# A change to a kernel

A Trainium2 kernel in Tile. Each change is traced through the code before it is run; then its result is given, and at the end why.

## The inputs

From the reference program:

~~~python
D_MODEL = 1024
BATCH = 1
SEQ = 1024
DEPTH = 2
DEC_BATCH = 8
DEC_SEQ = 4
PAST_LEN = 8192
PAGE_SIZE = 128
N_A_LAYERS = DEPTH // 2
N_B_LAYERS = DEPTH - N_A_LAYERS
GROUP_SIZE = 16
N_GROUPS = D_MODEL // GROUP_SIZE
STATE_N = 64
HEAD_DIM = 64
N_HEADS = D_MODEL // HEAD_DIM
N_KV_HEADS = 4
Q_PER_KV = N_HEADS // N_KV_HEADS
WINDOW = 128
D_FF = 4 * D_MODEL
EPS = 1e-6
DT_MIN = 1e-3
DT_MAX = 1e-1
F32 = jnp.float32
kernel_name = "yoco_s5_swa_sink_decoder_step"
_drawn_inputs = setup_inputs
def setup_inputs(seed: int = 0) -> dict:
    key = jax.random.key(seed)
    ks = jax.random.split(key, 32)
    def nrm(k, shape, scale):
        return jax.random.normal(k, shape, F32) * scale
    n_idx = jnp.arange(STATE_N, dtype=F32)
    a_shape = (N_A_LAYERS, N_GROUPS, STATE_N)
    return {
        "x_prompt": nrm(ks[0], (BATCH, SEQ, D_MODEL), 1.0),
        "x_sample": nrm(ks[1], (DEC_BATCH, DEC_SEQ, D_MODEL), 1.0),
        "state_ssm_re": nrm(ks[2], (N_A_LAYERS, DEC_BATCH, N_GROUPS, STATE_N), 0.5),
        "state_ssm_im": nrm(ks[3], (N_A_LAYERS, DEC_BATCH, N_GROUPS, STATE_N), 0.5),
        "cache_k": nrm(ks[4], (DEC_BATCH, WINDOW, N_KV_HEADS, HEAD_DIM), 1.0),
        "cache_v": nrm(ks[5], (DEC_BATCH, WINDOW, N_KV_HEADS, HEAD_DIM), 1.0),
        "norm_mix": 1.0 + nrm(ks[6], (DEPTH, D_MODEL), 0.02),
        "norm_ffn": 1.0 + nrm(ks[7], (DEPTH, D_MODEL), 0.02),
        "ssm_a_re": -0.5 + nrm(ks[8], a_shape, 0.01),
        "ssm_a_im": math.pi * n_idx + nrm(ks[9], a_shape, 0.01),
        "ssm_log_dt": jax.random.uniform(ks[10], (N_A_LAYERS, N_GROUPS), F32,
                                         minval=math.log(DT_MIN), maxval=math.log(DT_MAX)),
        "ssm_b_re": nrm(ks[11], (N_A_LAYERS, N_GROUPS, STATE_N, GROUP_SIZE), (2 * GROUP_SIZE) ** -0.5),
        "ssm_b_im": nrm(ks[12], (N_A_LAYERS, N_GROUPS, STATE_N, GROUP_SIZE), (2 * GROUP_SIZE) ** -0.5),
        "ssm_c_re": nrm(ks[13], (N_A_LAYERS, N_GROUPS, GROUP_SIZE, STATE_N), (2 * STATE_N) ** -0.5),
        "ssm_c_im": nrm(ks[14], (N_A_LAYERS, N_GROUPS, GROUP_SIZE, STATE_N), (2 * STATE_N) ** -0.5),
        "ssm_d": nrm(ks[15], (N_A_LAYERS, D_MODEL), 0.5),
        "ssm_w_glu": nrm(ks[16], (N_A_LAYERS, D_MODEL, 2 * D_MODEL), D_MODEL ** -0.5),
        "kv_norm": 1.0 + nrm(ks[17], (D_MODEL,), 0.02),
        "w_kv": nrm(ks[18], (D_MODEL, 2 * N_KV_HEADS * HEAD_DIM), D_MODEL ** -0.5),
        "k_norm": 1.0 + nrm(ks[19], (HEAD_DIM,), 0.02),
        "w_q": nrm(ks[20], (N_B_LAYERS, D_MODEL, N_HEADS * HEAD_DIM), D_MODEL ** -0.5),
        "q_norm": 1.0 + nrm(ks[21], (N_B_LAYERS, HEAD_DIM), 0.02),
        "attn_sinks": nrm(ks[22], (N_B_LAYERS, N_HEADS), 0.5),
        "w_o": nrm(ks[23], (N_B_LAYERS, N_HEADS * HEAD_DIM, D_MODEL), (N_HEADS * HEAD_DIM) ** -0.5),
        "w_up": nrm(ks[24], (DEPTH, D_MODEL, D_FF), D_MODEL ** -0.5),
        "w_down": nrm(ks[25], (DEPTH, D_FF, D_MODEL), D_FF ** -0.5),
    }
def setup_inputs(seed=0):
    import zlib
    import numpy as np
    out = dict(_drawn_inputs(seed))
    spreads = {}
    factors = {'ssm_a_re': 14.255, 'kv_norm': 2.865, 'k_norm': 2.827, 'q_norm': 8.0, 'attn_sinks': 8.0}
    for name, (base, spread) in spreads.items():
        noise = np.random.default_rng([zlib.crc32(name.encode()), seed]).standard_normal(out[name].shape)
        drawn = base * np.exp(spread * noise) if base else spread * noise
        out[name] = __import__('jax').numpy.asarray(drawn.astype(out[name].dtype))
    for name, factor in factors.items():
        out[name] = (out[name] * factor).astype(out[name].dtype)
    return out
~~~

## The kernel

This version passes the check below. Parts that the changes do not touch are left out, as marked.

~~~python
import math
from contextlib import ExitStack
import numpy as np
from concourse import mybir
import concourse.bass as bass
F=mybir.dt.float32; R=mybir.dt.float32r; I32=mybir.dt.int32
AF=mybir.ActivationFunctionType; OP=mybir.AluOpType
P=128; D=1024; NT=1056; NB=352; NH=528; KT=8; DFF=4096; EPS=1e-6
G=64; LC=8; NCH=128
SLOT=2176
TOK=[128*j for j in range(8)]+[NT-P]
NEG=-1e30
# ... lines 13 to 39 left out
    return dict(cst=c,nd=nd,ns=ns,sel=sel)
class Core:
    def __init__(self, ctx, tc, I, consts):
# ... lines 43 to 59 left out
        self.ex=g.tile([P,1216],F,name="ex"); self.ex2=g.tile([P,256],F,name="ex2")
# ... lines 61 to 70 left out
        self.rtok=self.sm(9)
        self.wi=0; self.wfree=None
    def psum(self, **tags):
        self.pools.close()
        self.pp={t:self.pools.enter_context(self.tc.tile_pool(name="ps_"+t,bufs=n,space=bass.MemoryType.PSUM,reuse_waits="tile")) for t,n in tags.items()}
# ... lines 76 to 79 left out
    def slot(self, i, dt=F, shape=(P,SLOT)):
        return self.g.tile(list(shape),dt,name=f"S{i}",tag=f"S{i}")
    def wt(self, i, dt=F, shape=(P,1024)):
        return self.g.tile(list(shape),dt,name=f"W{i}",tag=f"W{i}")
# ... lines 84 to 87 left out
        self.rbc=self.rt[:,0:NT]; self.tqa=self.rt[:,NT:2464]
# ... lines 89 to 91 left out
    def load(self, i, ap, kt, m):
        t=self.wt(i,F,(P,kt,m))
        self.nc.sync.dma_start(t,ap)
        return t
    def split(self, i, raw, gam=None, eng=None):
        nc=self.nc; kt,m=raw.shape[1],raw.shape[2]
        hi=self.wt(3+i,R,(P,kt,m)); lo=self.wt(6+i,R,(P,kt,m))
# ... lines 99 to 107 left out
    def prep(self, jobs):
        raws={}; ws={}; wid={}; lru=[0,1,2]
        at={}
        for i,j in enumerate(jobs):
            if j.get('w') is None: continue
            c=j.get('wid',lru[0]); lru.remove(c); lru.append(c); wid[i]=c
            at.setdefault(i-j.get('la',3),[]).append((0,i))
            at.setdefault(i-j.get('sa',2),[]).append((1,i))
        def loads(k):
            for o,i in at.get(k,[]):
                if o==0: raws[i]=self.load(wid[i],*jobs[i]['w'])
        def splits(k):
            for o,i in at.get(k,[]):
                if o==1: ws[i]=self.split(wid[i],raws.pop(i),jobs[i].get('gam'),jobs[i].get('eng'))
        return jobs,ws,loads,splits
    def run(self, st):
        jobs,ws,loads,splits=st
        prev=None
        for i,j in enumerate(jobs):
            loads(i)
            if 'pre' in j: j['pre']()
            if prev is not None: prev()
            if 'mid' in j: j['mid']()
            splits(i)
            prev=j['mm'](ws.pop(i,None))
        if prev is not None: prev()
    def acc_tile(self):
        return [self.bank("acc") for _ in range(3)]
    late=()
    def mm_tile(self, ps, hi, lo, c0, X, start=True, stop=True, mid=None, kts=None, K=None):
        nc=self.nc; K=K or len(X)
        for k in (kts if kts is not None else range(K)):
            if self.late and k: self.late.pop(0)()
            if len(self.late)>4: self.late.pop(0)()
            if mid is not None: mid(k)
            x=X[k]
            for part,w in ((0,hi),(1,hi),(0,lo)):
                wk=w[:,k,c0:c0+P]
                for nb in range(3):
                    nc.tensor.matmul(ps[nb][:,:NB],wk,x[:,part,nb*NB:(nb+1)*NB],
                        start=start and k==0 and part==0 and w is hi, stop=stop and k==K-1 and w is lo)
    def mm_last(self, ps, hi, lo, c0, X):
        for nb in range(3):
            for k,x in enumerate(X):
                if self.late and k: self.late.pop(0)()
                for part,w in ((0,hi),(1,hi),(0,lo)):
                    self.nc.tensor.matmul(ps[nb][:,:NB],w[:,k,c0:c0+P],x[:,part,nb*NB:(nb+1)*NB],start=k==0 and part==0 and w is hi,stop=k==len(X)-1 and w is lo)
    def nb(self,ap,i): return ap[:,i*NB:(i+1)*NB]
# ... lines 156 to 161 left out
    def xpart(self, x, t, gam, p, eng=None):
        nc=self.nc
        if gam is None:
            if p==0: nc.scalar.copy(t[:,0,:],x)
            else: (eng or nc.vector).tensor_tensor(t[:,1,:],x,t[:,0,:].bitcast(F),op=OP.subtract)
        else:
            if p==0: nc.scalar.mul(t[:,0,:],x,gam)
            else: nc.vector.scalar_tensor_tensor(t[:,1,:],x,gam,t[:,0,:].bitcast(F),op0=OP.mult,op1=OP.subtract)
    def xsq(self, x, first, tmp=None):
        nc=self.nc; tmp=self.sqx if tmp is None else tmp
        if first: nc.scalar.square(self.acc,x)
        else:
            nc.scalar.square(tmp,x)
            nc.vector.tensor_tensor(self.acc,self.acc,tmp,op=OP.add)
    def rms_tok(self):
        nc=self.nc
        ps=self.bank()
        for j in range(9):
            nc.tensor.matmul(ps[:,j:j+1],self.acc[:,TOK[j]:TOK[j]+P],self.ones,start=True,stop=True)
        r=self.rtok
        nc.vector.tensor_scalar(r,ps[:,:9],1.0/D,EPS,op0=OP.mult,op1=OP.add)
        nc.gpsimd.tensor_tensor(r,r,self.mhalf[:,:9],op=OP.pow)
        return r
    def bcast_tok(self, r, dst):
        nc=self.nc
        for j0,n in ((0,4),(4,4),(8,1)):
            ps=self.bank()
            for j in range(j0,j0+n):
                nc.tensor.transpose(ps[:,(j-j0)*P:(j-j0+1)*P],r[:,j:j+1].to_broadcast([P,P]),self.ident)
            if n>1: nc.scalar.copy(dst[:,j0*P:(j0+n)*P],ps)
            else: nc.scalar.copy(dst[:,1024:1056],ps[:,96:128])
    def mlp(self, w_up, w_down, X, H, final, first_mid=None):
        nc=self.nc; jobs=[]; kr=3 if first_mid else 1
        hs={}; first=[]
        free=list(H)
        def up(i):
            def mm(w):
                ps=self.acc_tile()
                def mid(k):
                    if i==0 and first_mid: first_mid(k)
                    if i==1 and k==kr: self.rms_tok()
                    if i==1 and k==kr+3: self.bcast_tok(self.rtok,self.rbc)
                self.mm_tile(ps,w[0],w[1],0,X,mid=mid)
                def evac():
                    c=free.pop(0); s=self.hl(c); hs[i]=(c,s)
                    for nb in range(3):
                        sl=slice(nb*NB,(nb+1)*NB)
                        t=self.tmp(); q=self.tmp()
                        nc.vector.scalar_tensor_tensor(t,ps[nb][:,:NB],0.0,self.rbc[:,sl],op0=OP.max,op1=OP.mult)
                        nc.scalar.square(s[:,0,sl],t)
                        nc.gpsimd.tensor_tensor(q,t,t,op=OP.mult)
                        nc.vector.tensor_tensor(s[:,1,sl],q,s[:,0,sl].bitcast(F),op=OP.subtract)
                if i==0:
                    first.append(evac); return None
                if i==1: first.pop()()
                return evac
            return dict(w=(w_up[:,i*P:(i+1)*P].rearrange("(k p) m -> p k m",p=P),8,P),mm=mm)
        def down(e,mp):
            def mm(w):
                Hs=[hs[4*e+k][1] for k in range(4)]
                pss=[self.acc_tile(),self.acc_tile()]
                def ev(j):
                    m=2*mp+j
                    for nb in range(3):
                        xn=self.nb(self.x[m],nb)
                        nc.vector.tensor_tensor(xn,xn,pss[j][nb][:,:NB],op=OP.add)
                    if e==7: final(m)
                if e==7 and mp==0:
                    for j in range(2): self.mm_tile(pss[j],w[0],w[1],j*P,Hs,kts=range(3))
                    for j in range(2): self.mm_tile(pss[j],w[0],w[1],j*P,Hs,kts=range(3,4))
                    ev(0)
                else:
                    self.mm_tile(pss[0],w[0],w[1],0,Hs)
                    ev(0)
                    (self.mm_last if e==7 and mp==3 else self.mm_tile)(pss[1],w[0],w[1],P,Hs)
                if mp==3:
                    for k in range(4): free.append(hs.pop(4*e+k)[0])
                return lambda: ev(1)
            return dict(w=(w_down[e*512:(e+1)*512,mp*256:(mp+1)*256].rearrange("(k p) m -> p k m",p=P),4,256),mm=mm)
        for e in range(8):
            for i in range(4*e+(1 if e else 0),min(4*e+5,32)): jobs.append(up(i))
            for mp in range(4): jobs.append(down(e,mp))
        return jobs
    def s_ops(self, gam, xd):
        nc=self.nc; V=nc.vector; A=nc.scalar; mult,add,sub=OP.mult,OP.add,OP.subtract
        op=[{} for _ in range(4)]; Z=lambda:None
        lo=lambda m: self.x[m][:,0:NH]; up=lambda m: self.x[m][:,NH:NT]
        d=self.ex[:,0:NH]; g1=self.ex[:,NH:2*NH]
# ... lines 250 to 298 stand in the diff
        op,ready,free,late=sops
        hd=self.dp.tile([32,P,NT],F,name="hd")
        wv=w_up.rearrange("(j a k) m -> a k j m",a=2,k=P)
        raw={}; sets={}; S={}
        EV=(7,9,0,2); OD=(1,3,5,4)
        def load(p):
# ... lines 305 to 315 stand in the diff
            if n=='1': src=a11
            if n=='2': src=a12
            if n=='4': src=a22
            if n=='5': src=Z.s[0]
            if n=='6': src=Z.s[1]; V.tensor_tensor(src,a11,Z.s[0],op=OP.subtract)
            if n=='7': src=Z.s[2]; V.tensor_tensor(src,a21,a11,op=OP.subtract)
            if n=='3': src=Z.s[3]; V.tensor_tensor(src,a12,Z.s[1],op=OP.add)
            A.copy(w[:,0],src)
            V.tensor_tensor(w[:,1],src,w[:,0].bitcast(F),op=OP.subtract)
            sets[p,n]=w
        def prod(p,n,js,bank,start,stop,mid=None):
            w=sets[p,n]
            for j in js:
                if mid: mid(j)
                o=op[j][n]
                for part,q in ((0,0),(1,0),(0,1)):
                    for h in range(2):
                        T.matmul(bank[:,h,0:264],w[:,q,j,:],o[:,part,264*h:264*h+264],start=start and j==js[0] and part==0 and q==0,stop=stop and j==js[-1] and q==1,skip_group_check=True)
        v2=lambda ap: ap.rearrange("p (h n) -> p h n",h=2)
        ns=[0,0]
        def tot(a,bank):
            s=self.tqa[:,NH*(ns[0]%2):NH*(ns[0]%2)+NH]; ns[0]+=1
            V.tensor_tensor(v2(s),v2(a),bank[:,:,0:264],op=OP.add); return s
        def emit(s,p,i,h):
            V.scalar_tensor_tensor(s,s,0.0,self.rbc[:,NH*h:NH*h+NH],op0=OP.max,op1=OP.mult)
# ... lines 341 to 346 stand in the diff
            def slot(n):
                def mm(_):
                    if n=='1':
                        b['A']=self.pp["A"].tile([P,2,512],F,name="b_A",tag="b_A")
                        prod(p,'1',range(4),b['A'],True,True)
                        return lambda: A.copy(v2(c1),b['A'][:,:,0:264])
                    if n=='2':
                        prod(p,'2',range(4),q('2'),True,True)
                        return lambda: emit(tot(c1,b['2']),p,0,0)
                    if n=='2a': prod(p,'2',range(3),q('2'),True,True)
                    if n=='2b':
# ... lines 358 to 403 stand in the diff
            return [dict(mm=slot(n),mid=mid(i)) for i,n in enumerate(ORD)]
        hs={}
        def hload(e):
            hs[e]=[self.hl(i) for i in (OD if e%2 else EV)]
            for k in range(4): nc.sync.dma_start(hs[e][k][:,1,:].bitcast(F),hd[4*e+k])
        def xload(m):
            self.x[m]=self.g.tile([P,NT],F,name=f"x{m}",tag=f"x{m}"); nc.sync.dma_start(self.x[m],xd[m])
        def hsplit(e,k):
            t=hs[e][k]; r=t[:,1,:].bitcast(F)
            A.copy(t[:,0,:],r); V.tensor_tensor(t[:,1,:],r,t[:,0,:].bitcast(F),op=OP.subtract)
# ... lines 414 to 419 stand in the diff
                        xn=self.nb(self.x[m],nb)
                        V.tensor_tensor(xn,xn,pss[j][nb][:,:NB],op=OP.add)
                    if e==7: final(m)
                self.mm_tile(pss[0],w[0],w[1],0,hs[e])
                ev(0)
                (self.mm_last if e==7 and mp==3 else self.mm_tile)(pss[1],w[0],w[1],P,hs[e])
# ... lines 426 to 441 stand in the diff
        S=self.Ss=[self.slot(i) for i in range(13)]; W=[self.wt(i) for i in range(9)]; X=self.x; ident=self.ident
        mult,add,sub=OP.mult,OP.add,OP.subtract
        x_t=[s[:,0:2048].rearrange("p (r d) -> p r d",r=2) for s in S[9:13]]
        def pc(t,a,n): return t[:,a:a+n]
        v3=lambda ap,g: ap.rearrange("p (g n) -> p g n",g=g)
        E_=[pc(S[i],0,1024).rearrange("p (c g k) -> p c g k",c=2,g=4) for i in (0,1)]
        U_=[v3(pc(S[i],1024,1152),8) for i in (0,1)]
        PT_=[v3(pc(S[i],0,1024),8) for i in (2,3)]
# ... lines 450 to 454 left out
        zs=v3(pc(S[7],1024,512),4)
# ... lines 456 to 467 left out
        ex=self.ex
        ap9=pc(ex,0,576).rearrange("p (c g t) -> p c g t",c=2,g=32)
        Shi=pc(ex,576,512).rearrange("p (c b g) -> p c b g",c=2,b=8)
        Hf=pc(ex,1088,64).rearrange("p (c g) -> p c g",c=2)
        rho8=pc(ex,1152,32); rp=pc(ex,1184,8); Dg=pc(ex,1192,8); ssq=pc(ex,1200,9)
# ... lines 473 to 527 left out
        are=pc(pr,0,32); aim=pc(pr,32,32); ldt=pc(pr,64,32); dt=pc(pr,96,32)
# ... lines 529 to 533 left out
        pg=self.bank()
        T.matmul(pg,self.selg,g2,start=True,stop=True)
        MAG=12582912.0
        def vexp(dst,src,n,t):
            k=t[:,0:n]; r=t[:,n:2*n]; q=t[:,2*n:3*n]; kf=t[:,3*n:4*n]; ki=kf.bitcast(I32)
            cf=[1/5040.,1/720.,1/120.,1/24.,1/6.,0.5,1.0]
            stt=V.scalar_tensor_tensor; ts=V.tensor_scalar
            return [lambda: ts(r,src,88.0,-87.0,op0=OP.min,op1=OP.max),
                lambda: ts(k,r,1.4426950408889634,MAG,op0=mult,op1=add),
                lambda: ts(k,k,MAG,None,op0=sub),
                lambda: stt(r,k,-0.693359375,r,op0=mult,op1=add),
                lambda: stt(r,k,2.12194440e-4,r,op0=mult,op1=add),
                lambda: ts(k,k,127.0,None,op0=add),
                lambda: ts(q,r,cf[0],None,op0=mult),
                lambda: V.tensor_copy(ki,k)]+[lambda c=c: stt(q,q,c,r,op0=add,op1=mult) for c in cf[1:2]]+[
                lambda: ts(ki,ki,23,None,op0=OP.logical_shift_left)]+[lambda c=c: stt(q,q,c,r,op0=add,op1=mult) for c in cf[2:]]+[
                lambda: stt(dst,q,1.0,kf,op0=add,op1=mult)]
# ... lines 551 to 556 left out
        ts,stt=V.tensor_scalar,V.scalar_tensor_tensor
        w1,w2,w3,w4,nr=[pc(pr,576+32*i,32) for i in range(5)]
        A1=[lambda: ts(th[:,1,:],th[:,0,:],8.0,None,op0=mult),
# ... lines 560 to 563 left out
            lambda: ts(kk,kk,MAG,None,op0=sub)]
        A1+=[lambda c=c,src=src: stt(rr,kk,-c,src,op0=mult,op1=add) for c,src in ((c1,thf),(c2,rr),(c3,rr))]
        A1+=[lambda: ts(rr,rr,3.1415925,-3.1415925,op0=OP.min,op1=OP.max),
            lambda: stt(ra,rr,-1.0,rr,op0=mult,op1=OP.max),
# ... lines 568 to 577 left out
        A.activation(pc(W[6],256,256),ra,AF.Sin,scale=-1.0,bias=self.halfpi)
# ... lines 579 to 599 left out
        for c,src in ((0,cn),(1,sn)):
            PL.tensor_copy(B16[:,c,:,1],src[:,1,:]); PL.tensor_copy(A8[:,c,:,1],src[:,5,:])
        pt=[pt0,pt1]
        for lo,j in ((2,2),(4,3),(8,4)): grow(PL,B16,lo,lo,sd(j),pt)
# ... lines 604 to 606 left out
        V.tensor_tensor(w3,ab[1],aim,op=mult)
        V.tensor_tensor(w2,nr,are,op=mult)
        V.tensor_tensor(w4,ab[1],are,op=mult)
        V.tensor_tensor(nr,nr,aim,op=mult)
        V.tensor_tensor(w2,w2,w3,op=add)
        V.tensor_tensor(w4,w4,nr,op=sub)
# ... lines 613 to 620 left out
        for lo,n,s in ((2,1,1),(3,2,2),(5,4,4)):
# ... lines 622 to 678 left out
        def s1_e(ft,eng=PL,t=None):
            gs=gsl(ft); t=[a[:,0:448].rearrange("p (g t e) -> p g t e",g=4,t=7) for a in t or pt]
            E=E_[ft%2]
# ... lines 682 to 684 left out
        def s1_q(ft):
# ... lines 686 to 692 left out
            t0,t1=[sp[ft-1][:,c,:].rearrange("p (g t e) -> p g t e",g=4,t=8) for c in range(2)]
# ... lines 694 to 750 left out
        def s2_rot(ft,part):
            E=E_[ft%2]; Er,Ei=E[:,0],E[:,1]; tt=V.tensor_tensor
            t0,t1=[t[:,0:512].rearrange("p (g k) -> p g k",g=4) for t in (dt0,dt1)]
            s=sp[ft]; Sr,Si=[s[:,c].rearrange("p (g k) -> p g k",g=4) for c in range(2)]
            if part:
# ... lines 756 to 762 left out
                tt(Hr,Hr,Sr,op=sub); tt(Hi,Hi,Si,op=add)
                return
            tt(t0,Si,Ei,op=mult); tt(t1,Sr,Ei,op=mult)
            tt(Sr,Sr,Er,op=mult); tt(Si,Si,Er,op=mult)
            tt(Sr,Sr,t0,op=add); tt(Si,Si,t1,op=sub)
# ... lines 768 to 770 left out
        def s3_y(ft,mid):
            A.copy(Hf[:,:,gsl(ft)],H_[:,:,:,136])
            Tt=T_[ft%2]; U=U_[ft%2]; Q=Q_[ft%2]
            for b in range(2):
                if b: mid()
# ... lines 776 to 785 left out
        def s3_zt(ft):
# ... lines 787 to 794 left out
            A.copy(zs[0:8].rearrange("p t (g c) -> p g t c",g=8),pb[0:8,:].rearrange("p (g t c) -> p g t c",g=8,t=4))
        def s3_zT(ft):
# ... lines 797 to 802 left out
            for t in range(4):
                T.transpose(pb[:,(3-t)*8:(3-t)*8+8],zs[0:8,t,:],ident[0:8,0:8])
            A.copy(X[ft][:,1024:1056],pb[:,0:32])
        ok=lambda i: 0<=i<8
        zl=self.zs=[]
        def split_z(n,eng=None):
            for k in range(len(zl),n): zl.append(self.xsplit(X[k],self.ZO[k],eng=eng))
        self.psum(aux=3,s=2,c=1)
        s1_e(0); s1_p0(); s1_u(0); xs_row(0); s1_U(0); s1_PT(0); s1_q(0); s1_p(1); xs_row(1)
        for i in range(-1,7):
# ... lines 813 to 815 left out
            K=lambda: s1_K(i+1) if ok(i+1) else None
            if ok(i): s3_y(i,K)
            else: K()
# ... lines 819 to 827 left out
        self.psum(aux=5,acc=3); self.new_rt()
# ... lines 829 to 858 left out
    def glu(self, w, final, tail, rest, states, last):
        nc=self.nc; I=self.I
        def first(wt):
            ps=self.g0=self.acc_tile(); done=[0]
            def go(n):
                self.mm_tile(ps,wt()[0],wt()[1],0,self.zs,kts=range(done[0],n),K=8); done[0]=n
            return go
        self.glu_first=first
        xs=self.ex[0:32,0:1024]
# ... lines 868 to 874 left out
                for i in range(4):
                    r=4*h+i
                    nc.tensor.transpose(pb[:,i*P:i*P+P],x_t[r//2][:,r%2,c],self.ident)
                nc.scalar.copy(self.x[m][:,0:1024].rearrange("p (k t) -> p t k",t=8)[:,4*h:4*h+4,:],pb.rearrange("p (t k) -> p t k",t=4))
                return
            pb=self.bank()
            nc.tensor.transpose(pb[:,0:32],xs[:,c],self.ident[:32,:32])
            nc.scalar.copy(self.x[m][:,1024:1056],pb[:,0:32])
# ... lines 883 to 896 stand in the diff
                    else:
                        for nb in range(3):
                            t=self.tmp(); xn=self.nb(self.x[m],nb)
                            nc.vector.tensor_tensor(t,ps[nb][:,:NB],self.nb(self.rbc,nb),op=OP.mult)
                            nc.vector.tensor_tensor(xn,xn,t,op=OP.add)
                        final(m)
                return evac
            c0=(D if gate else 0)+m*P
            d=dict(w=(w[:,c0:c0+P].rearrange("(k p) m -> p k m",p=P),8,P),mm=mm)
# ... lines 906 to 912 stand in the diff
        nc=self.nc; I=self.I; V=nc.vector; A=nc.scalar; T=nc.tensor; PL=nc.gpsimd
        gkv=self.gcol[:,24:32]; gq=self.gcol[:,32:40]
        self.kf=[self.acc,self.sqx]
        self.q=[None]*8; self.vw=self.ex2
        t18=self.sm(18); s18=self.sm(18)
        rb=self.rtok.unsqueeze(2).to_broadcast([P,9,2])
        pend=[]
        def norm(dst,g,sq):
# ... lines 921 to 933 left out
            def bc(i):
# ... lines 935 to 938 left out
                if n>1: d=dst()[:,j0*P:(j0+n)*P]; s=pb
                else: d=dst()[:,1024:1056]; s=pb[:,96:128]
                V.scalar_tensor_tensor(d,d,g,s,op0=OP.mult,op1=OP.mult)
            return [lambda: A.square(sq(),dst()),ms,spread]+[lambda i=i: bc(i) for i in range(3)]
        nrm=[]
        sc={}
        def norm_row(dst,g):
            if not sc:
                t=self.slot(qs[3],R)
                sc['hi']=t[:,0:NT]; sc['lo']=t[:,NT:2*NT]; sc['b']=self.g.tile([P,592],R,name="exb",tag="exb")[:,0:P]
                A.copy(sc['b'].rearrange("p (h n) -> p h n",h=2),self.bones.unsqueeze(2).to_broadcast([P,2,64]))
            e=self.ex
            rs=[e[:,64:416],e[:,768:1120]]; us=[e[:,416:768],self.tq[3],self.tq[2]]
            def lo(i):
                V.tensor_tensor(self.nb(sc['lo'],i),self.tq[i],self.nb(sc['hi'],i).bitcast(F),op=OP.subtract)
            def sq():
                for i in range(3):
                    d=self.nb(dst(),i)
                    A.square(self.nb(sc['hi'],i),d); PL.tensor_tensor(self.tq[i],d,d,op=OP.mult)
                for i in range(3): lo(i)
            pbs=[None]*3
            def a(i):
                pb=pbs[i]=self.bank()[:,:NB]; r=rs[i%2]; u=us[i]
                T.matmul(pb,sc['b'],self.nb(sc['hi'],i),start=True,stop=False)
                T.matmul(pb,sc['b'],self.nb(sc['lo'],i),start=False,stop=True)
# ... lines 964 to 971 left out
            def c(i):
                d=self.nb(dst(),i); V.scalar_tensor_tensor(d,d,g,us[i],op0=OP.mult,op1=OP.mult)
# ... lines 974 to 980 left out
        def tile(dst,g,w,gam,kt=None,old=False,last=False):
            def mm(wt):
                ps=self.acc_tile()
                def mid(k):
                    if kt==1:
                        if k==1: self.rms_tok()
                        if k==4: self.bcast_tok(self.rtok,self.rbc)
                    if k>3 and nrm: nrm.pop(0)()
                    if last and self.early and k: self.early.pop(0)()
                self.mm_tile(ps,wt[0],wt[1],0,X,mid=mid)
                def evac_n():
                    rest=nrm[:] if kt is None else []
                    if rest: nrm.clear()
                    for nb in range(3): V.tensor_tensor(self.nb(dst(),nb),ps[nb][:,:NB],self.nb(self.rbc,nb),op=OP.mult)
                    for f in rest: f()
                    nrm.extend(norm_row(dst,g))
                    if kt!=1: nrm.pop(0)()
                def evac():
                    while nrm: nrm.pop(0)()
                    for nb in range(3): A.copy(self.nb(dst(),nb),ps[nb][:,:NB])
                    pend.extend(norm(dst,g,(lambda: self.sq7) if last else (lambda: self.tqa[:,0:NT])))
                if kt==0: A.preload_act_table_set('natural_log_exp_and_others'); k0.append(evac_n); return None
                if kt==1: k0.pop()()
                return evac if old else evac_n
            return dict(w=(w.rearrange("(k p) m -> p k m",p=P),8,P),mm=mm,gam=gam)
        vps=[]
        def vjob(h):
            def mm(wt):
                vps.append(wt)
                if h==0: return None
                ob=[]
                self.v=self.slot(vs)[:,0:2048].rearrange("p (b d) -> p b d",b=8)
                def ev(j):
                    o=ob[j//2][:,(j%2)*256:(j%2)*256+256]
                    A.mul(self.v[:,j,:] if j<8 else self.vw,o,self.rtok[:,j:j+1])
                for j in range(9):
                    if j%2==0: ob.append(self.bank("acc"))
                    o=ob[-1][:,(j%2)*256:(j%2)*256+256]
                    for k in range(8):
                        x=X[k]; hi,lo=vps[k//4]
                        xh=x[:,0,TOK[j]:TOK[j]+P]; xl=x[:,1,TOK[j]:TOK[j]+P]
                        T.matmul(o,xh,hi[:,k%4,:],start=k==0,stop=False)
                        T.matmul(o,xh,lo[:,k%4,:],start=False,stop=False)
                        T.matmul(o,xl,hi[:,k%4,:],start=False,stop=k==7)
# ... lines 1025 to 1032 left out
            return dict(w=(I['w_kv'][512*h:512*h+512,256:512].rearrange("(k p) m -> p k m",p=P),4,256),mm=mm,gam=gkv[:,4*h:4*h+4])
        def q(m):
            if self.q[m] is None:
                t=self.slot(qs[m//2])
                self.q[m]=t[:,0:NT]; self.q[m+1]=t[:,NT:2*NT]
            return self.q[m]
        jobs=[tile(lambda t=t: self.kf[t],self.gqk[:,1:2],I['w_kv'][:,128*t:128*t+128],gkv,kt=t) for t in range(2)]
        jobs+=[vjob(0),vjob(1)]
        nv=len(jobs)+1
        jobs+=[tile(lambda m=m: q(m),self.gqk[:,0:1],I['w_q'][0][:,128*m:128*m+128],gq,old=m>5,last=m==7) for m in range(8)]
        jobs[nv]['sa']=1
        return jobs
    def attn(self, X, out, final):
        nc=self.nc; I=self.I; V=nc.vector; A=nc.scalar; T=nc.tensor; PL=nc.gpsimd
        mult,add,sub=OP.mult,OP.add,OP.subtract
        ident=self.ident; dma=nc.sync.dma_start
        Z=lambda:None
        CH=((0,2),(2,4),(4,6),(6,8))
        def setup():
            f32=lambda ap: ap.bitcast(F)
            Z.ex=self.g.tile([P,592],F,name="exb",tag="exb"); Z.nd=Z.ex[:,0:256]
# ... lines 1054 to 1074 left out
        st=[[self.sm(4) for _ in range(4)] for _ in range(2)]
# ... lines 1076 to 1088 left out
        live={}
# ... lines 1090 to 1129 left out
        def split_o(s):
            v,b=divmod(s,8)
            if Z.oh is None: Z.oh=self.g.tile([P,2,2,2,288],R,name="oh",tag="rt")
# ... lines 1133 to 1139 left out
        def oproj(v,c,m):
            n=256 if c<3 else 288
            pb=self.bank("acc"); o=Z.oh[:,c%2,:,:,:n]
            hi,lo=wts[v,m//4]; c0=(m%4)*P
# ... lines 1144 to 1192 left out
        def s_trans(v):
            S=Z.Ss; pb=self.bank("acc")
# ... lines 1195 to 1208 left out
        def outk():
            pb=self.bank("acc"); o=Z.ok
# ... lines 1211 to 1217 left out
        def early(i):
# ... lines 1219 to 1221 left out
            if i==4: scores(0,"acc"); soft(0)
            if i in (3,5): self.pend.pop(0)()
        self.early=[lambda i=i: early(i) for i in range(7)]
        def start():
# ... lines 1226 to 1228 left out
            self.scb=self.slot(X[2])[:,0:1152].rearrange("p (j n) -> p j n",j=9)
# ... lines 1230 to 1233 left out
        def w_load(v):
            for h in range(2):
                raws[h]=self.load(h,I['w_o'][0][256*v:256*v+256,512*h:512*h+512].rearrange("(k p) m -> p k m",p=P),2,512)
        def outs(n,last=False):
            for i in range(min(n,len(todo))):
                v,c,m=todo.pop(0)
                pend.append((c,m,oproj(v,c,m),m%4==1 and not last))
# ... lines 1241 to 1289 left out
        def ajob(i):
            def mm(w):
                if i==0:
                    self.psum(sc=2,pt=2,pv=1,acc=3); self.auxtag="acc"
# ... lines 1294 to 1296 left out
            return dict(mm=mm)
        def tail(w):
# ... lines 1299 to 1304 left out
            self.auxtag="aux"; self.new_rt()
            return None
        return [ajob(i) for i in range(8)]+[dict(mm=tail)]
    def y_out(self, slots, y_p, y_s):
        nc=self.nc; self.late=[]; n=[0]; bufs=[]
        yp=y_p[0].rearrange("(b p) d -> p b d",p=P); ys=y_s.rearrange("b q d -> q b d")
        def part(m,i):
            c=slice(m*P,m*P+P)
            def go():
                if not bufs: bufs.extend(self.slot(k) for k in slots)
# ... lines 1315 to 1323 left out
                    for q in range(4): nc.sync.dma_start(ys[3-q][:,c],o[8*q:8*q+8,0:P])
            return go
        def final(m):
            self.late.extend(part(m,i) for i in range(3))
        return final
def yoco_kernel(tc, I, C, out):
    with ExitStack() as ctx:
        c=Core(ctx,tc,I,C)
# ... lines 1332 to 1338 stand in the diff
            X1[m]=c.xsplit(c.x[m],XS[m]); c.xsq(c.x[m],m==0)
        up,f=c.mlp_s(I['w_up'][0],I['w_down'][0],so,xd,x1); jobs+=up; last.update(f)
        jobs+=c.kvq(X1,H[:4],H[4],out)
        XS2=H[:4]+[XS[i] for i in (0,1,2,5)]; H2=[H[4]]+[XS[i] for i in (3,4,6,7)]
        X2=[None]*8
        def x2(m,a,b,p):
            if X2[m] is None: X2[m]=c.hl(XS2[m])
            c.xpart(c.x[m][:,a:b],X2[m][:,:,a:b],g[:,40+m:41+m],p)
        jobs+=c.attn(XS,out,x2)
        def sq(m): c.xsq(c.x[m],m==0,c.rbc if m%2 else c.sqx)
        up=c.mlp(I['w_up'][1],I['w_down'][1],X2,H2,c.y_out(XS2[:4],out['y_p'],out['y_s']),sq)
        up[0].update(wid=2,la=2,sa=1,pre=lambda: c.psum(aux=2,acc=6),eng=c.nc.gpsimd); up[1].update(wid=0,sa=1); up[2].update(wid=1)
        st.append(c.prep(jobs+up))
        def early():
            _,ws,loads,splits=st[0]
# ... lines 1354 to 1358 left out
        st.append(c.ssm([out['re_p'],out['im_p']],[out['re_s'],out['im_s']],early))
        c.run(st[0])
        while c.late: c.late.pop(0)()
_INS=['x_prompt','x_sample','state_ssm_re','state_ssm_im','cache_k','cache_v','norm_mix','norm_ffn','ssm_a_re','ssm_a_im','ssm_log_dt',
      'ssm_b_re','ssm_b_im','ssm_c_re','ssm_c_im','ssm_d','ssm_w_glu','kv_norm','w_kv','k_norm','w_q','q_norm','attn_sinks','w_o','w_up','w_down']
_OUTS=[('y_p',(1,1024,1024)),('y_s',(8,4,1024)),('re_p',(1,1,64,64)),('im_p',(1,1,64,64)),('k_p',(1,128,4,64)),('v_p',(1,128,4,64)),
       ('re_s',(1,8,64,64)),('im_s',(1,8,64,64)),('k_s',(8,128,4,64)),('v_s',(8,128,4,64))]
def kernel(**inputs):
# ... lines 1367 to 1370 left out
    arrays,I,C,out={},{},{},{}
    for name in _INS:
        a=np.ascontiguousarray(inputs[name])
        arrays[f"in_{name}_dram"]=a
        I[name]=nc.dram_tensor(f"in_{name}_dram",a.shape,mybir.dt.from_np(a.dtype),kind="ExternalInput").ap()
# ... lines 1376 to 1384 left out
~~~

## The check

Each version is built for the chip and then run in the instruction-level simulator with its race detector on. The run must end, and the outputs must be finite and agree with the reference within bounds. A version can fail by a data race, a semaphore race, a deadlock, NaN or inf, wrong values, a read of memory that it has not written, or a refusal by the build. The simulator fills memory that was never written with NaN and refuses most reads of bytes that still belong to an earlier tile. Tile gives a tile its slot at its first write; tiles of one tag take their slots in the order in which the code first writes them, while other ready work may be reordered; a deadlock over slots is found when the kernel is built.

## Change 1, to the kernel above

~~~diff
--- before.py
+++ after.py
@@ -250,49 +250,48 @@
         def two(i):
             t=self.slot(i,R); return [t[:,1088*u:1088*u+NT].rearrange("p (a n) -> p a n",a=2) for u in range(2)]
         def xt(m): return self.g.tile([P,2,NH],R,name=f"xo{m}",tag=f"x{m}")
-        def put(j,n,dst,src,g=None):
+        def hi(j,n,dst,src,g=None):
             op[j][n]=dst
-            if g is None:
-                A.copy(dst[:,0],src); V.tensor_tensor(dst[:,1],src,dst[:,0].bitcast(F),op=sub)
-            else:
-                A.mul(dst[:,0],src,g); V.scalar_tensor_tensor(dst[:,1],src,g,dst[:,0].bitcast(F),op0=mult,op1=sub)
+            if g is None: A.copy(dst[:,0],src)
+            else: A.mul(dst[:,0],src,g)
+            def low():
+                if g is None: V.tensor_tensor(dst[:,1],src,dst[:,0].bitcast(F),op=sub)
+                else: V.scalar_tensor_tensor(dst[:,1],src,g,dst[:,0].bitcast(F),op0=mult,op1=sub)
+            return low
         ga=lambda j: gam[:,2*j:2*j+1]; gb=lambda j: gam[:,2*j+1:2*j+2]
-        def t1(j,dst):
-            V.tensor_tensor(d,up(2*j),lo(2*j),op=sub); put(j,'5',dst,d,ga(j))
-        def t2(j,dst):
-            A.mul(g1,up(2*j+1),gb(j))
-            V.scalar_tensor_tensor(Z.e,d,ga(j),g1,op0=mult,op1=sub); put(j,'6',dst,Z.e)
-        def t3(j,dst):
-            V.scalar_tensor_tensor(g1,up(2*j),ga(j),g1,op0=mult,op1=sub); put(j,'7',dst,g1)
-        def t4(j,dst=None):
-            V.scalar_tensor_tensor(Z.e,lo(2*j+1),gb(j),Z.e,op0=mult,op1=add)
-            if dst is not None: put(j,'4',dst,Z.e)
-        b11=lambda j,dst: put(j,'1',dst,lo(2*j),ga(j))
-        b21=lambda j,dst: put(j,'2',dst,lo(2*j+1),gb(j))
-        b22=lambda j,dst: put(j,'3',dst,up(2*j+1),gb(j))
+        stt=V.scalar_tensor_tensor
+        def diff(j): V.tensor_tensor(d,up(2*j),lo(2*j),op=sub)
+        def gx(j): A.mul(g1,up(2*j+1),gb(j))
+        def s2(j): stt(Z.e,d,ga(j),g1,op0=mult,op1=sub)
+        def s4(j): stt(d,lo(2*j+1),gb(j),Z.e,op0=mult,op1=add)
+        def s3(j): stt(Z.e,up(2*j),ga(j),g1,op0=mult,op1=sub)
+        def own(j):
+            l=[hi(j,'3',xt(2*j+1),g1),hi(j,'4',xt(2*j),d)]
+            for f in l: f()
+        def full(j,t12,b,t3):
+            diff(j); l5=hi(j,'5',t12[1],d,ga(j)); gx(j); l1=hi(j,'1',b[0],lo(2*j),ga(j))
+            s2(j); l5(); l6=hi(j,'6',t12[0],Z.e); l2=hi(j,'2',b[1],lo(2*j+1),gb(j))
+            l1(); s4(j); l6(); l2(); s3(j); l7=hi(j,'7',t3,Z.e); own(j); l7()
         def ready(m):
             self.xsq(self.x[m],m==0)
             nc.sync.dma_start(xd[m],self.x[m])
             if m==1:
                 Z.e=self.g.tile([P,592],F,name="exb",tag="exb")[:,0:NH]
-                a=two(7); t1(0,a[1]); t2(0,a[0]); a=two(11); t3(0,a[0]); t4(0,a[1])
-                a=two(10); b11(0,a[0]); b21(0,a[1]); Z.h=two(12); b22(0,Z.h[0])
-            if m==3:
-                a=two(9); t1(1,a[1]); t2(1,a[0]); t3(1,Z.h[1]); t4(1)
-                b11(1,xt(0)); b21(1,xt(1))
+                Z.h=two(12); full(0,two(10),two(7),Z.h[0])
+            if m==3: full(1,two(11),two(9),Z.h[1])
         def free(k):
+            if k==0:
+                t=two(8); diff(2); l5=hi(2,'5',t[1],d,ga(2)); gx(2); s2(2); l5(); l6=hi(2,'6',t[0],Z.e); s4(2); l6(); s3(2)
             if k==1:
-                a=two(8); put(1,'4',a[0],Z.e); b22(1,a[1])
-            if k==2: a=two(0); t1(2,a[1]); t2(2,a[0])
-            if k==3: b11(2,xt(2)); b21(2,xt(3))
-            if k==4: a=two(1); t3(2,a[0]); t4(2,a[1])
-            if k==5: Z.h=two(3); b22(2,Z.h[0])
-            if k==6: Z.b=two(2); t1(3,Z.b[1]); b11(3,xt(4))
+                t=two(0); l=[hi(2,'1',t[0],lo(4),ga(2)),hi(2,'2',t[1],lo(5),gb(2))]
+                for f in l: f()
+                own(2)
+            if k==2: Z.b=two(2); hi(3,'1',Z.b[0],lo(6),ga(3))()
+            if k==3: Z.h=two(1); hi(2,'7',Z.h[0],Z.e)()
+            if k==4: Z.t=two(3); diff(3); hi(3,'5',Z.t[1],d,ga(3))()
         def late(n):
-            if n==0: b21(3,xt(5)); t2(3,Z.b[0])
-            if n==1: t3(3,Z.h[1])
-            if n==2: Z.c=two(5); t4(3,Z.c[0])
-            if n==3: b22(3,Z.c[1])
+            if n==0: l2=hi(3,'2',Z.b[1],lo(7),gb(3)); gx(3); s2(3); l6=hi(3,'6',Z.t[0],Z.e); l2(); s4(3); l6()
+            if n==1: s3(3); own(3); hi(3,'7',Z.h[1],Z.e)()
         return op,ready,free,late
     def mlp_s(self, w_up, w_down, sops, xd, final):
         nc=self.nc; V=nc.vector; A=nc.scalar; T=nc.tensor; jobs=[]; Z=lambda:None
@@ -305,11 +304,11 @@
             ts=[self.wt(0,F,(P,4,256)),self.wt(2,F,(P,4,256))] if p%2==0 else [self.wt(1,F,(P,4,256)),Z.E[0].rearrange("p (j m) -> p j m",j=4)]
             for a in range(2): nc.sync.dma_start(ts[a],wv[a][:,:,256*p:256*p+256])
             raw[p]=ts
-        TAG=(3,6,5,8,4,7)
+        TAG=(3,6,None,5,8,4,7)
         ORD0='1256473'; ORD='1265743'
         def prep(p,n):
             r1,r2=raw[p]; i=(ORD if p else ORD0).index(n)
-            w=self.wt(TAG[i],R,(P,2,4,P)) if i<6 else Z.w6
+            w=self.wt(TAG[i],R,(P,2,4,P)) if i!=2 else Z.w6
             a11,a21,a12,a22=r1[:,:,0:P],r1[:,:,P:256],r2[:,:,0:P],r2[:,:,P:256]
             if n in '56' and (p,1) not in S:
                 S[p,1]=Z.s[0]; V.tensor_tensor(Z.s[0],a21,a22,op=OP.add)
@@ -341,6 +340,14 @@
             q=Z.st[ns[1]%4]; ns[1]+=1
             A.square(q,s); nc.sync.dma_start(hd[2*p+i][:,NH*h:NH*h+NH],q)
         c1,u2,u3=self.sqx[:,0:NH],self.sqx[:,NH:NT],self.ex[:,0:NH]
+        def room(k):
+            if k==5: t=self.slot(5); Z.E=[t[:,0:1024],t[:,1088:2112]]
+            if k==6: Z.w6=self.slot(4,R)[:,0:1024].rearrange("p (a j m) -> p a j m",a=2,j=4)
+            if k==7:
+                t=self.slot(6); Z.E+=[t[:,0:1024]]
+                Z.st=[t[:,1088+NH*i:1088+NH*i+NH] for i in range(2)]+[self.ex[:,NH:2*NH],self.g.tile([P,592],F,name="exb",tag="exb")[:,0:NH]]
+            if k in (5,7): Z.s=[e[:,512*i:512*i+512].rearrange("p (j m) -> p j m",j=4) for e in Z.E[1:3] for i in range(2)]
+            if k==6: prep(0,'5')
         def pair(p):
             b={}
             def q(n): b[n]=self.pp["q"].tile([P,2,512],F,name="b_q",tag="b_q"); return b[n]
@@ -358,46 +365,39 @@
                         prod(p,'2',(3,),b['2'],False,True)
                         def f(): b['s']=tot(c1,b['2'])
                         return f
-                    if n=='5': prod(p,'5',range(4),q('5'),True,True,(lambda j: self.rms_tok() if j==2 else None) if p==0 else None)
+                    if n=='5': prod(p,'5',range(4),q('5'),True,True,(lambda j: self.rms_tok() if j==0 else None) if p==0 else None)
+                    if n=='4a': prod(p,'4',(0,1),q('4'),True,True)
+                    if n=='4b':
+                        prod(p,'4',(2,3),b['4'],False,True)
+                        def f():
+                            emit(b['s'],p,0,0); emit(b['s2'],p,1,1); emit(tot(u3,b['4']),p,1,0)
+                        return f
                     if n=='4':
                         prod(p,'4',range(4),q('4'),True,True)
-                        if p: return lambda: emit(tot(u3,b['4']),p,1,0)
+                        return lambda: emit(tot(u3,b['4']),p,1,0)
                     if n=='6':
-                        prod(p,'6',range(4),b['A'],False,True,(lambda j: self.bcast_tok(self.rtok,self.rbc) if j==2 else None) if p==0 else None)
-                        def f():
-                            A.copy(v2(u2),b['A'][:,:,0:264])
-                            if p==0: emit(b['s'],p,0,0)
-                        return f
+                        prod(p,'6',range(4),b['A'],False,True)
+                        return lambda: A.copy(v2(u2),b['A'][:,:,0:264])
                     if n=='7':
-                        prod(p,'7',range(4),b['A'],False,True)
+                        prod(p,'7',range(4),b['A'],False,True,(lambda j: self.bcast_tok(self.rtok,self.rbc) if j==2 else None) if p==0 else None)
                         def f():
                             A.copy(v2(u3),b['A'][:,:,0:264])
-                            s=tot(u3,b['5'])
-                            emit(s,p,1,1)
-                            if p==0: emit(tot(u3,b['4']),p,1,0)
+                            b['s2']=tot(u3,b['5'])
+                            if p: emit(b['s2'],p,1,1)
                         return f
                     if n=='3':
                         prod(p,'3',range(4),b['5'],False,True)
                         return lambda: emit(tot(u2,b['5']),p,0,1)
                 return mm
             if p==0:
-                def m0():
-                    self.psum(aux=2,A=1,q=2)
-                    t=self.slot(4); Z.E=[t[:,0:1024],t[:,1088:2112]]
-                    t=self.slot(6); Z.E+=[t[:,0:1024]]; Z.st=[t[:,1088+NH*i:1088+NH*i+NH] for i in range(2)]
-                    Z.s=[e[:,512*i:512*i+512].rearrange("p (j m) -> p j m",j=4) for e in Z.E[1:3] for i in range(2)]
-                    prep(0,'5'); late(0); load(1)
-                def m4():
-                    Z.w6=self.g.tile([P,2,4,P],R,name="w6",tag="x6")
-                    t=self.g.tile([P,2,NH],F,name="hst",tag="x7"); Z.st+=[t[:,0],t[:,1]]
-                    prep(0,'3')
-                mids=[m0,lambda: (prep(0,'6'),late(1)),lambda: (late(2),prep(0,'4')),lambda: (prep(0,'7'),late(3)),m4,None,
-                    lambda: prep(1,'1'),lambda: prep(1,'2')]
-                return [dict(mm=slot(n),**({'mid':f} if f else {})) for n,f in zip(('1','2a','5','2b','6','4','7','3'),mids)]
+                mids=[lambda: (self.psum(aux=2,q=2,A=1),room(7),late(0),load(1)),lambda: prep(0,'6'),None,lambda: prep(0,'4'),lambda: late(1),
+                    lambda: prep(0,'7'),lambda: prep(0,'3'),lambda: prep(1,'1'),lambda: prep(1,'2')]
+                return [dict(mm=slot(n),**({'mid':f} if f else {})) for n,f in zip(('1','2a','5','2b','6','4a','7','4b','3'),mids)]
             def mid(i):
                 def f():
                     if i==1 and p<15: load(p+1)
-                    if i==4 and p==15: hload(0); xload(0); xload(1)
+                    if i==2 and p==15: hload(0)
+                    if i>4 and p==15: hsplit(0,2*i-10); hsplit(0,2*i-9)
                     if i<5: prep(p,ORD[i+2])
                     elif p<15: prep(p+1,ORD[i-5])
                 return f
@@ -414,6 +414,7 @@
         def down(e,mp):
             def mm(w):
                 pss=[self.acc_tile(),self.acc_tile()]
+                if e==0 and mp==0: pss.reverse()
                 def ev(j):
                     m=2*mp+j
                     for nb in range(3):
@@ -426,16 +427,17 @@
                 return lambda: ev(1)
             def mid():
                 if e==0 and mp==0:
-                    hsplit(0,0); self.psum(aux=2,acc=6)
-                    for k in range(1,4): hsplit(0,k)
-                if e==0 and mp<3: xload(2*mp+2); xload(2*mp+3)
-                if mp==0 and e<7: hload(e+1)
+                    self.psum(aux=2,acc=6)
+                    for m in range(8): xload(m)
+                if mp==(e==0) and e<7: hload(e+1)
                 if mp>1 and e<7: hsplit(e+1,2*mp-4); hsplit(e+1,2*mp-3)
-            return dict(w=(w_down[e*512:(e+1)*512,mp*256:(mp+1)*256].rearrange("(k p) m -> p k m",p=P),4,256),mm=mm,mid=mid)
+            d=dict(w=(w_down[e*512:(e+1)*512,mp*256:(mp+1)*256].rearrange("(k p) m -> p k m",p=P),4,256),mm=mm,mid=mid)
+            if e==0 and mp<3: d['la'],d['sa']=((7,3),(7,1),(3,1))[mp]
+            return d
         for p in range(16): jobs+=pair(p)
         for e in range(8):
             for mp in range(4): jobs.append(down(e,mp))
-        return jobs,dict(load=lambda: load(0),prep=lambda: (prep(0,'1'),prep(0,'2')))
+        return jobs,dict(load=lambda: load(0),prep=lambda: (prep(0,'1'),prep(0,'2')),free=lambda k: (free(k),room(k)))
     def ssm(self, out_p, out_s, early):
         nc=self.nc; I=self.I; V=nc.vector; A=nc.scalar; PL=nc.gpsimd; T=nc.tensor
         self.psum(aux=8)
@@ -883,14 +885,23 @@
         def job(i):
             m=i//2; gate=i%2==0
             def mm(wt):
-                ps=self.acc_tile() if i else self.g0
+                ps=self.g0 if i==0 else self.acc_tile() if i!=14 else None
                 def mid(k):
                     if i==0 and k==4: rest()
                     if i==0 and k==6: states()
-                    if i==15: last['free'](k)
                     if i in(1,3):
                         for u in range(3*k//2,3*(k+1)//2): resid(4*(i//3)+u//3,u%3)
-                self.mm_tile(ps,wt[0],wt[1],0,self.zs,mid=mid,kts=None if i else range(3,8),K=8)
+                if i==14: last['w']=wt; return None
+                if i==15:
+                    pg=self.acc_tile(); wg=last['w']
+                    for k in range(9):
+                        if k<8: self.mm_tile(pg,wg[0],wg[1],0,self.zs,kts=(k,),K=8)
+                        if k==7:
+                            for nb in range(3): nc.scalar.activation(self.nb(self.rbc,nb),pg[nb][:,:NB],AF.Sigmoid)
+                        if k:
+                            self.mm_tile(ps,wt[0],wt[1],0,self.zs,kts=(k-1,),K=8)
+                            last['free'](k-1)
+                else: self.mm_tile(ps,wt[0],wt[1],0,self.zs,mid=mid,kts=None if i else range(3,8),K=8)
                 def evac():
                     if gate:
                         for nb in range(3): nc.scalar.activation(self.nb(self.rbc,nb),ps[nb][:,:NB],AF.Sigmoid)
@@ -906,7 +917,7 @@
             if i==0: d.update(pre=pre,wid=1,eng=nc.gpsimd)
             if i==1: d['mid']=lambda: self.psum(aux=2,acc=6)
             if i==13: d['pre']=lambda: last['load']()
-            if i==14: d['mid']=lambda: last['prep']()
+            if i==15: d['mid']=lambda: last['prep']()
             return d
         return [job(i) for i in range(16)]
     def kvq(self, X, qs, vs, out):
@@ -1332,7 +1343,7 @@
         g=c.gcol; st=[]
         XS=[7,9,10,11,12,8,0,2]; H=[1,3,5,4,6]
         xd=c.dp.tile([8,P,NT],F,name="xd")
-        so=c.s_ops(g[:,16:24],xd); last=dict(free=so[2])
+        so=c.s_ops(g[:,16:24],xd); last={}
         jobs=c.glu(I['ssm_w_glu'][0],so[1],None,lambda: st[1][0](),lambda: st[1][1](),last)
         X1=[None]*8
         def x1(m):
~~~

### Trace

1. Hunks in order.
- `s_ops`: `put` becomes `hi`/`low`; operands move among tags S7 to S12, S8, S0 to S3 and x{m}. Scratch is `d`, `g1` (in `ex`) and `Z.e` (tag exb).
- `TAG`/`prep`: the third prepared weight, instead of the seventh, lives in `Z.w6`.
- - `room(k)` is new: S5 gives `Z.E[0:2]`, S4 gives `Z.w6`, S6 gives the third `Z.E` entry and `Z.st[0:2]`, and exb gives a fourth stage.
- `pair`: p=0 becomes nine jobs with `4a`/`4b`; PSUM is aux=2, q=2, A=1; p=15 loads and splits H early.
- `down`: `pss.reverse`, `la`/`sa`, `xload`, `hload` placement. The returned dict's `free` is now `(free(k),room(k))`.
- `glu`: job 14 defers its matmuls into job 15, which loops nine times. `prep` moves to job 15, and `last` starts empty.

2. `s_ops`, j=0 through `full`. `diff` writes `d`; '5' reads it; `s2` writes `Z.e`; `l5()` precedes `s4`, which overwrites `d`; `l6()` precedes `s3`, which overwrites `Z.e`. `own` then copies `g1` and `d`, and `l7()` reads `Z.e`. The values equal the old ones: '6' = d·ga−g1, '4' = lo·gb+'6', '7' = up·ga−g1, '3' = g1. `own` writes `xt(1)`, `xt(0)` after the last read of x1 and x0, so those tags turn over cleanly.

3. j=2 and j=3. `free(0)` leaves `g1`, `d`, `Z.e`; `free(1)` uses `g1` and `d` in `own(2)`; `free(3)` uses `Z.e`; only `free(4)` writes `d` again. `free(4)` reads x6 alone. Is x7 read before it is final? `late(0)` does that, in pair 0's first `mid`, after job 15's evac. Closed by `if prev is not None: prev()` standing before `j['mid']()`.

4. GLU job 15. `pg` takes k=0..7 and `ps` takes k-1 for k=1..8. Starts and stops fall at 0 and 7 because `K=8` is passed. The sigmoid writes `rbc` at k=7, after job 13's evac, which ran at job 14. The two acc tiles use six banks. Weights: ids cycle 1,0,2, so job 14 is in W5/W8 and job 15 in W4/W7; `prep(0,'1')` and `prep(0,'2')` write W3/W6, job 13's. No clash.

5. PSUM for the pairs: aux 2 banks + q 2×2 + A 2 = 8, which the Trainium skill's PSUM page gives as the total per partition. '4a' starts the group over j=0,1 and '4b' continues it with `start` False, in the same two banks, no other group opening there. '4' takes the q buffer of '2', whose reader `tot(c1,b['2'])` is issued at job '6', before '4a'. `b['s2']` reads `b['5']` at job '4b', before '3' adds to it. The two `tqa` halves: `s` is 0, `s2` is 1, the '4' total reuses 0 after `emit(b['s'])`. This holds.

6. Who calls `room`, and how often? The dict has `free=lambda k: (free(k),room(k))`, and `last.update(f)` installs it before the run. Job 15 runs `for k in range(9)` with `if k: ... last['free'](k-1)`, so the arguments are 0,1,...,7. Thus `room(5)`, `room(6)` and `room(7)` all run there. `mids[0]` of pair 0 is `lambda: (self.psum(aux=2,q=2,A=1),room(7),late(0),load(1))`. So `room(7)` runs twice. Nothing in its `if k==7:` body makes the second call a no-op.

7. State by hand.
- `room(5)`: `Z.E=[E0,E1]`, both in S5; `Z.s` has two entries in E1. `prep(0,'5')` at k=6 needs only `Z.s[0]`, and `Z.w6` was just made. Good.
- First `room(7)`: `t`=T1, tag S6. `Z.E=[E0,E1,T1a]`, `Z.s` = two pieces of E1 and two of T1a, `Z.st` has T1 pieces and an exb tile.
- Second `room(7)`: `t`=T2, tag S6 again. `Z.E+=[t[:,0:1024]]` gives `[E0,E1,T1a,T2a]`. `Z.st` is rebuilt on T2. `Z.s` is rebuilt from `Z.E[1:3]`, which is `[E1,T1a]`, so `Z.s[2]` and `Z.s[3]` stay on T1.
The first exb tile is never accessed and takes no slot.

8. Do T1 and T2 share a slot? `slot(i)` uses `tag=f"S{i}"` in pool `g`, whose bufs line is left out. Each slot is 2176·4 = 8704 bytes; thirteen are 113152 bytes, nine W tiles of 4096 are 36864, eight x tiles of 4224 are 33792: 183808 bytes. The Trainium skill's SBUF page gives about 208 KiB usable, 212992 bytes, so two buffers per tag cannot fit. One S6 buffer exists.

9. Lifetimes. T1 is first written by `prep(0,'7')` in the `mid` of '4a' (`src=Z.s[2]`), then by `prep(0,'3')`, and again by every `prep(p,'7')` and `prep(p,'3')` through p=15. T2 is first written at job '3' of pair 0: '4b's `f` runs `emit(b['s'],p,0,0)`, whose `A.square(q,s)` has `q=Z.st[0]`, on T2. T2 cannot take S6 until T1's last accessor, in `prep(15,...)`, is done.

10. Can `prep(15)` complete without that square? The square reads a `tqa` half, and `tot` rewrites that half at its next turn: the '4' total in that same `f`. That total must wait for the square. It is the reader that frees `b['4']`; without it the q bank is not released. Two q buffers then run out: pair 1's '2' needs the bank of '4', so pair 1's later products do not issue. Weights in W3 to W8 are released only by those products, so prep of later pairs cannot be written, and `prep(15,'7')` never comes. T1's release waits for `prep(15)`, which waits on T2's write, which waits on T1's release. The cycle is closed on every order.

11. Could swapping the order help, with T2 taken first? T2's last accessors are the emits of pair 15, whose products need `prep(p,'7')` through T1. The same cycle runs the other way.

12. Remaining places. exb: `Z.e`'s last use is `late(1)` in job '6', and the new exb tile is first written by the fourth emit, later; this closes. `hload(0)` at p=15, i=2 fills slots 7,9,0,2, which hold exactly operands '1' and '2', both consumed. Down weights: W0 and W2 are free when p=15 uses W1 and `Z.E[0]`; the split of mp=0 goes to W3/W6, consumed by then. `pss.reverse()` only swaps which of the two acc tiles is written first. None of these adds a fault.

13. Weighing. The single fault is the second `room(7)`, which leaves `Z.s[2:4]` on an earlier S6 tile and `Z.st[0:2]` on a later one, with interleaved lives in one buffer. It is certain on every schedule and is met while slots are assigned, before any value is computed. The forecast is a deadlock over slots found when the kernel is built.

Verdict before the run: it deadlocks (chance of passing: 5 in 100).

### Result

The version deadlocked.

~~~text
DeadlockException: Deadlock detected!
Tile S6_3803 (needed by I-4023, InstActivation from kernel.py::341) is waiting for a slot of tag 'S6' (without tag= or offset=, a tile's tag is its name) of pool 'g' (bufs=1); all of that tag's slots are held by S6_3781.
If the tiles on a line above must be live at the same time, raise bufs= for their tag or give some of them another tag.
  line 1392, in kernel: with _tile.TileContext(nc) as tc:
~~~

## Trying a fix

Steps 6 to 10 found this fault. `S6_3781`, which holds the only buffer (`bufs=1`), is the first `room(7)` tile, still under `Z.s[2:4]`; `S6_3803` is the second, and `I-4023`, `A.square(q,s)` at line 341, waits there. One call must go: the one in `mids`, since job 15 already makes it.

~~~diff
--- before.py
+++ after.py
@@ -391,5 +391,5 @@
                 return mm
             if p==0:
-                mids=[lambda: (self.psum(aux=2,q=2,A=1),room(7),late(0),load(1)),lambda: prep(0,'6'),None,lambda: prep(0,'4'),lambda: late(1),
+                mids=[lambda: (self.psum(aux=2,q=2,A=1),late(0),load(1)),lambda: prep(0,'6'),None,lambda: prep(0,'4'),lambda: late(1),
                     lambda: prep(0,'7'),lambda: prep(0,'3'),lambda: prep(1,'1'),lambda: prep(1,'2')]
                 return [dict(mm=slot(n),**({'mid':f} if f else {})) for n,f in zip(('1','2a','5','2b','6','4a','7','4b','3'),mids)]
~~~

One S6 tile now carries `Z.s[2:4]` and `Z.st[0:2]`, in disjoint columns that end at 2144 of 2176, so no tile waits for another. `room(7)` still runs after the last read of z7 and before `prep(0,'6')`. The exb stage is first written after `late(1)`. No space is added. The risk is a fault that the deadlock hid in the early H loads, the down weights or the left-out lines; the printed orders of these close. Chance of passing: 88 in 100.

The patched version passed the check.

The run confirms that one S6 tile can carry both uses, and the changed version as a whole passes; no hunk was tested alone, and the patched version was not run on a chip. The patch cures the fault and gives up no part of the change. "One call must go" is too strong: a second call that reused the first tile would do, and so would leaving `room(7)` out of the `free` lambda. That `S6_3781` is the first tile is likely, not printed.

## Why change 1 failed

Two tiles of one tag whose uses interleave cannot both be live when the tag has one buffer; that it has one comes from the message's `bufs=1`. Before the change, `m0` made the S6 tile itself, once, and took both `Z.s[2:4]` and the first two stages of `Z.st` from it. Nothing else called that code, so no older views could remain.

On a chip. The build stops while the instructions are being ordered, so no program exists and nothing reaches a chip.

The trace in hindsight. Steps 6, 7 and 9 decided it: the double call, the stale `Z.E[1:3]`, and the first write by the square at job '3'.

Step 10 is false in one link: "pair 1's '2' needs the bank of '4'". The two q buffers hold '4' and '5', and either would serve. '5' is stuck too: the total of '3' rewrites `tqa` half 1, still waiting for the square into `Z.st[1]`, on the same second tile. The cycle stands.

Step 8 rested on a left-out pool line and inferred one buffer from 183808 bytes; the message settles that. The trace named no second fault, and none showed once this one was gone. The failing build ran none of the places found clean in steps 2 to 5 and 12; the patched version ran through all those places and passed, though it tested none of them alone.

To carry over. When a setup helper is hooked into an existing callback, count every call by its argument, over the whole loop and at every other place that calls the helper; a second call that makes a new tile of the same tag and appends to a list can leave old and new views live together in one slot.
